# A change to a kernel

A Trainium2 kernel in raw Bass. Each change is traced through the code before it is run; then its result is given, and at the end why.

## The inputs

From the reference program:

~~~python
D_MODEL = 1024
BATCH = 1
SEQ = 256
DEPTH = 2
GRID_W = 64
CTX_LEN = 256
N_MIXERS = 2
MIXER_ATTN = 0
MIXER_POOL = 1
N_HEADS = 8
HEAD_DIM = 64
V_DIM = 2 * HEAD_DIM
QK_WIDTH = N_HEADS * 2 * HEAD_DIM
V_WIDTH = N_HEADS * V_DIM
ROPE_BASE = 10000.0
ROPE_PAIRS_PER_AXIS = HEAD_DIM // 4
POOL_WINDOWS = (2, 4, 8, 16)
N_POOL_GROUPS = len(POOL_WINDOWS)
POOL_GROUP = D_MODEL // N_POOL_GROUPS
D_FF = -(-8 * D_MODEL // (3 * 256)) * 256
Q_BLOCK = 128
ALPHA = (2.0 * DEPTH) ** 0.25
BETA = (8.0 * DEPTH) ** -0.25
LN_EPS = 1e-5
N_MOD = 6
N_ATTN_LAYERS = (DEPTH + 1) // 2
N_POOL_LAYERS = DEPTH // 2
DEPTH_2 = 1
NORM_EPS = 1e-6
REL_BUCKETS = 32
REL_MAX_DIST = 2048
A_HEADS = 8
A_IDX_HEADS = 4
A_IDX_DIM = 64
A_TOPK_MAX = 256
B_HEADS = 8
B_KV_HEADS = 2
B_GROUP = B_HEADS // B_KV_HEADS
B_CMP_LEN = 32
B_CMP_STRIDE = 16
B_SEL_LEN = 64
B_SEL_TOPK_MAX = 16
B_WINDOW = 512
B_Q_BLOCK = 64
C_GROUPS = ((128, 1), (512, 4), (2048, 16))
C_HEADS_PER_GROUP = 4
C_PAD = 2048
def setup_inputs(seed=0):
    out = dict(first_inputs(seed))
    for name, value in second_inputs(seed + 1).items():
        if name != "x":
            out[name + "_2"] = value
    return out
def setup_inputs(seed=0):
    import zlib
    import numpy as np
    out = dict(_drawn_inputs(seed))
    spreads = {}
    factors = {'b_mod': 4.26,
     'attn_lambda': 8.0,
     'attn_subln_g': 22.889,
     'pool_scale': 20.444,
     'qk_norm_g_2': 3.462}
    for name, (base, spread) in spreads.items():
        noise = np.random.default_rng([zlib.crc32(name.encode()), seed]).standard_normal(out[name].shape)
        drawn = base * np.exp(spread * noise) if base else spread * noise
        out[name] = jnp.asarray(drawn.astype(out[name].dtype))
    for name, factor in factors.items():
        out[name] = (out[name] * factor).astype(out[name].dtype)
    return out
~~~

## The kernel

This version passes the check below. Parts that the changes do not touch are left out, as marked.

~~~python
from contextlib import ExitStack
import numpy as np
import concourse.bass as bass
from concourse import mybir
F32 = mybir.dt.float32
F32R = mybir.dt.float32r
ALU = mybir.AluOpType
ACT = mybir.ActivationFunctionType
AX = mybir.AxisListType.X
P = 128
SEQ = 256
TT = SEQ // P
D = 1024
KC = D // P
NB = 512
PK = 4
HEADS = 8
HD = 64
# ... lines 19 to 21 left out
RMS_EPS = 1e-6
# ... lines 23 to 35 left out
Z_BLOCKS = [(512, 964), (1476, 1860), (1860, 2268), (964, 1476), (2268, 2780),
# ... lines 37 to 39 left out
N_CMP = (SEQ - CMP_LEN) // CMP_STRIDE + 1
C_GROUPS = ((128, 1), (512, 4), (2048, 16))
BUCKETS, MAX_DIST = 32, 2048
REL_HEADS = 28
# ... lines 44 to 46 left out
SS_AQ, SS_AK, SS_BQ, SS_KS, SS_KW, SS_CQ, SS_CK, SS_N = 0, 8, 9, 17, 19, 21, 33, 45
# ... lines 48 to 96 left out
        lo, hi = np.clip(t - w // 2, 0, SEQ), np.clip(t + w - w // 2, 0, SEQ)
# ... lines 98 to 103 left out
def w_panels(a):
    out = []
    def add(key, w, kg, chunks, lo, hi, at=None):
        at = kg * PK if at is None else at
        src = w[at * P:(at + chunks) * P, lo:hi].rearrange("(c p) n -> p c n", p=P)
        out.append((key, [(src, 0, hi - lo)], chunks, hi - lo))
    def ffn(name, w_in, w_out):
        for nb in range(FNB):
            for kg in range(2):
                rows = w_in[kg * PK * P:(kg + 1) * PK * P, :]
                parts = [(rows[:, h * D_FF + nb * 256:h * D_FF + nb * 256 + 256]
# ... lines 115 to 122 stand in the diff
        for nb in range(2):
            add(("wo", nb, kg), a["attn_w_o"][0], kg, PK, nb * NB, nb * NB + NB)
    ffn("ffn0", a["ffn_w_in"][0], a["ffn_w_out"][0])
    out.append((("pool", 0, 0), [(a["pool_w"][0].rearrange("g (c p) n -> p (g c) n", p=P), 0, 256)], 8, 256))
    ffn("ffn1", a["ffn_w_in"][1], a["ffn_w_out"][1])
    w_in = a["w_in_2"][0]
    for nb, (lo, hi) in enumerate(Z_BLOCKS[:Z_BESIDE]):
        for kg in range(2):
# ... lines 131 to 135 left out
    for kind, nb, br, kg in DENSE:
        key = dense_key(kind, nb, br) + (kg,)
# ... lines 138 to 144 left out
    for kg in range(2):
        for nb in range(2):
# ... lines 147 to 149 left out
def build(nc, a, out, scratch):
    panels = w_panels(a)
    panel_at = {key: i for i, (key, *_) in enumerate(panels)}
    with ExitStack() as ctx:
        def sb(name, cols, parts=P):
            return ctx.enter_context(nc.sbuf_tensor(name, [parts, cols], F32))
        def sem(name):
            return ctx.enter_context(nc.semaphore(name))
        def v3(ap, a_):
            return ap.rearrange("p (a b) -> p a b", a=a_)
        def parts(name, cols_, stack=ctx):
            return [stack.enter_context(nc.sbuf_tensor(f"{name}_{x}", [P, cols_], F32R)) for x in ("hi", "lo")]
# ... lines 162 to 165 left out
        with ExitStack() as shared:
            ff_parts = parts("ff", FC * SEQ, shared)
            shared.enter_context(nc.sbuf_tensor("between", [P, 12288 - 2 * FC * SEQ], F32))
            hc_lo = shared.enter_context(nc.sbuf_tensor("hc_lo", [P, KC * 2 * SEQ], F32R))
        with ExitStack() as shared:
            shared.enter_context(nc.sbuf_tensor("under_features", [P, TT * ZW], F32))
# ... lines 172 to 177 left out
        x_tok = sb("x_tok", TT * D)[:].rearrange("p (t n) -> p t n", t=TT)
        y_tok = sb("y_tok", TT * D)[:].rearrange("p (t n) -> p t n", t=TT)
# ... lines 180 to 194 left out
        small = sb("small", 368)
# ... lines 196 to 207 left out
        hT = [v3(p_[:], KC) for p_ in h_parts]
# ... lines 209 to 227 left out
        bias = v3(aux[:, 0:REL_HEADS * SEQ], REL_HEADS)
# ... lines 229 to 257 left out
        banks_raw = ctx.enter_context(nc.psum_tensor("bank", [P, 8 * NB], F32))
        psum = [banks_raw[:, NB * i:NB * i + NB] for i in range(8)]
        filled = [sem(f"bank_filled{i}") for i in range(8)]
        emptied = [sem(f"bank_emptied{i}") for i in range(8)]
        w_landed = [sem(f"w_landed{i}") for i in range(RING)]
        w_used = sem("w_used")
        w_hi, w_lo, w_lo_mix, h_hi = sem("w_hi_by_act"), sem("w_lo_by_dve"), sem("mix_lo_by_pool"), sem("h_hi_done")
        mod_landed = [sem(f"mod_landed{i}") for i in range(MODS)]
        mod_acc = sem("mod_acc")
        x_landed, ctx_landed, c_landed = sem("x_landed"), sem("ctx_landed"), sem("c_landed")
        table_landed, cols_landed, lam_landed = sem("table_landed"), sem("cols_landed"), sem("lam_landed")
        turn_landed, late_tokens = sem("rope_turn_landed"), sem("late_tokens_low")
        ln_landed, g_landed = sem("ln_landed"), {2: sem("g1_bias_landed"), 5: sem("g2_bias_landed")}
        lam_sum, lam_exp, gates_done = sem("lam_sum"), sem("lam_exp"), sem("gates_done")
        pair_hi = sem("pair_out_hi")
        rows_landed, poolm_landed, psc_landed = sem("rows_landed"), sem("pool_m_landed"), sem("pscale_landed")
        srow_done, srow_stored, bias_landed = sem("srow_done"), sem("srow_stored"), sem("bias_landed")
        consts_done, csil_done = sem("consts_done"), sem("csil_done")
        dve_step = sem("dve_step")
        rope_done, x_done, g1_used, g2_used, ln_used = (
            sem("rope_done"), sem("x_done"), sem("g1_used"), sem("g2_used"), sem("ln_rows_used"))
# ... lines 279 to 285 stand in the diff
        rel_used, l_done, exp2_done, p_done = (
            sem("rel_used"), sem("logits_done"), sem("exp2_done"), sem("p_done"))
        cmp_l_done, cmp_exp_done, cmp_p_done, spread_done, v_spread_done = (
            sem("cmp_logits_done"), sem("cmp_exp_done"), sem("cmp_p_done"), sem("spread_done"), sem("v_spread_done"))
        out_stored = sem("out_stored")
# ... lines 291 to 306 left out
        block = ctx.enter_context(nc.Block())
# ... lines 308 to 318 left out
        def wait_emptied(eng, key):
            b, n = where[key]
            eng.wait_ge(emptied[b], n)
# ... lines 322 to 329 left out
        def raw_panel(i):
            _, _, chunks, width = panels[i]
            return ring[i % RING][:, 0:chunks * width].rearrange("p (c n) -> p c n", c=chunks)
        def panel_part(i, x):
            _, _, chunks, width = panels[i]
# ... lines 335 to 350 left out
            def split_to(i):
                while nxt[0] <= min(i, len(panels) - 1):
                    if nxt[0] in ordinal:
                        one(nxt[0])
                    nxt[0] += 1
# ... lines 356 to 358 left out
        def last_panel(stage, nb):
            return max(i for i, (key, *_) in enumerate(panels) if key[:2] == (stage, nb))
# ... lines 361 to 370 left out
        def mod_half_panel(eng, m):
# ... lines 372 to 377 left out
            rows = a["w_mod"][l, :, comp * D:(comp + 1) * D].rearrange("(p j) n -> p j n", j=KC)
            eng.dma_start(modhalf[m % MODS], rows[:, j0:j0 + KC // 2, :]).then_inc(mod_landed[m % MODS], 16)
        def mod_is_row(comp):
            return comp in (2, 5, 6, 7, 8, 11)
        HALF_AT = {("ffn0", nb): m for nb, m in ((0, 8), (1, 9), (3, 10), (4, 11), (6, 12), (7, 13), (9, 14))}
# ... lines 383 to 389 stand in the diff
        NMIN, SUM0, SUM1, MIXED, HEAD = 176, 128, 144, 160, 184
        PAIRS = {"A": 4, "B": 4, "C": 2}
        UNITS2 = [(kind, qt, pr) for kind in "BCA" for qt in range(TT) for pr in range(PAIRS[kind])]
        SEGS = {"A": 1, "B": 2, "C": 3}
        O_BLOCK = {"A": 0, "B": 8, "C": 16}
        pieces = [panel + (tt,) for panel in DENSE for tt in range(TT)]
# ... lines 396 to 458 left out
        def _(pe):
# ... lines 460 to 469 left out
            def fills(ins, key):
                ins.then_inc(filled[where[key][0]], 1)
            def panel(key):
                i = panel_at[key]
                assert i == next_panel[0], key
                next_panel[0] += 1
                if i not in ordinal:
                    wait_landed(pe, i)
                    return [raw_panel(i)]
                wait_hi(pe, i)
                wait_lo(pe, i)
                return [panel_part(i, 0), panel_part(i, 1)]
            def mm(o, l, r, start, stop, **kw):
                return nc.tensor.matmul(o, l, r, start=start, stop=stop, **kw)
            def product(o, ls, rs_, start, stop, **kw):
                pairs = [(0, 0)] if len(ls) == 1 else [(0, 0), (0, 1), (1, 0)]
                for n, (x, y) in enumerate(pairs):
                    ins = mm(o, ls[x], rs_[y], start and n == 0, stop and n == len(pairs) - 1, **kw)
                return ins
            def release(key, ins, filled_key=None):
                if filled_key is None:
                    ins.then_inc(w_used, 1)
                    released[0] += 1
                    done[panel_at[key]] = (w_used, released[0])
                else:
                    b, n = where[filled_key]
                    done[panel_at[key]] = (filled[b], n)
            def gemm(stage, lhs, tts, nb, width, groups, inputs=lambda c: (), pool="gemm"):
# ... lines 498 to 520 stand in the diff
                            bank = psum[where[(stage, nb, tt)][0]]
                            for c in range(lo, hi):
# ... lines 523 to 532 stand in the diff
                        mod_sums(sums[kg])
            def transposes(key, sources, pool="gemm"):
                bank = take(key, pool)
# ... lines 536 to 538 left out
                fills(ins, key)
# ... lines 540 to 552 left out
            def mod_sums(comp):
                pe.wait_ge(mod_acc, 2 * turn_of[comp] + 2)
                if mod_is_row(comp):
                    for half in range(2):
                        bank = take(("mod", comp, half), "misc")
                        fills(mm(bank[:, :], ones[:, :], modacc[:, half, :], True, True), ("mod", comp, half))
                else:
                    bank = take(("mod", comp, 0), "misc")
                    for j in range(KC):
                        ins = mm(bank[:, j:j + 1], modacc_raw[:, j * P:(j + 1) * P], ones[:, 0:1], True, True)
# ... lines 563 to 570 stand in the diff
                        ins = nc.tensor.transpose(bank[:, tt * P:(tt + 1) * P], y_tok[:, tt, ch * P:(ch + 1) * P], ident)
                        if tt == TT - 1:
                            fills(ins, (stage, ch))
            def token_tile(x, c, tt):
                return [x_[:, c, tt * P:(tt + 1) * P] for x_ in x]
            def ffn(name):
                for nb in range(FNB):
# ... lines 578 to 595 stand in the diff
                gemm_by_tile(name + "_out", lambda tt, c: token_tile(ffT, c, tt), OUT_GROUPS,
                             lambda c: ((name, "u", c // 2),), {2: 8, 5: 10} if name == "ffn0" else {})
# ... lines 598 to 757 left out
            def wo(nb, kg, tt):
# ... lines 759 to 807 left out
            for nb in range(2):
                for tt in range(TT):
                    bank = take(("poolw", nb, tt))
                    for g in (2 * nb, 2 * nb + 1):
                        for c in range(2):
                            ins = mm(bank[:, (g % 2) * 256:(g % 2) * 256 + 256],
                                     pooledT[:, 2 * g + c, tt * P:(tt + 1) * P], w[:, 2 * g + c, :],
# ... lines 815 to 823 stand in the diff
                key = dense_key(kind, nb, br)
                if tt == 0:
                    dense_w[key] = panel(key + (kg,))
                if kg == 0:
                    take(key + (tt,), pool)
                width = Z_BLOCKS[nb][1] - Z_BLOCKS[nb][0] if kind == "z" else NB
                bank = psum[where[key + (tt,)][0]][:, 0:width]
                chunks = 2 if (kind, br) == ("branch", 2) else PK
                last = kind == "branch" or kg == 1
# ... lines 833 to 845 left out
            def scores2(u, pool):
# ... lines 847 to 849 left out
                banks = [take(("S2", u, i), pool) for i in range(4 if kind == "C" else 2)]
# ... lines 851 to 893 left out
            def cmp_scores():
                wait_emptied(pe, "kcT")
                banks = [take(("cmpS", half), "cmp") for half in range(2)]
# ... lines 897 to 968 left out
            for nb, (lo, hi) in enumerate(Z_BLOCKS[:Z_BESIDE]):
                gemm("z", lambda tt, c: token_tile(hT, c, tt), range(TT), nb, hi - lo, HALVES,
                     inputs=lambda c: (("z_h", c),), pool="z")
# ... lines 972 to 1008 left out
            def mixed_transposes(half):
                pe.wait_ge(mix_done, half + 1)
                for ch in range(PK * half, PK * half + PK):
                    transposes(("mixed", ch), [y_tok[:, tt, ch * P:(ch + 1) * P] for tt in range(TT)], "mixed")
            mixed_transposes(0)
# ... lines 1014 to 1020 stand in the diff
        def _(act):
            def split_hi(i):
                wait_hi_free(act, i)
                wait_landed(act, i)
                nc.scalar.activation(panel_part(i, 0), raw_panel(i), ACT.Copy).then_inc(w_hi, 1)
# ... lines 1026 to 1032 stand in the diff
            def shifted(shift, scale):
                return lambda ch: dict(bias=modcol[:, shift, ch:ch + 1], scale=modcol[:, scale, ch:ch + 1])
            def row_load(dst, src, sem_):
                act.dma_start(dst, src.partition_broadcast(P)).then_inc(sem_, 16)
            def bias_row(dst, l, comp, sem_):
                row_load(dst, a["b_mod"][l, comp * D:(comp + 1) * D], sem_)
# ... lines 1039 to 1047 left out
            act.dma_start(lam_in, a["attn_lambda"][0].partition_broadcast(P)).then_inc(lam_landed, 16)
            act.dma_start(big[:, 11776:12160], a["const_turn"]).then_inc(turn_landed, 16)
            act.wait_ge(c_landed, 32)
# ... lines 1051 to 1056 stand in the diff
                for part, slot in ((CONTEXT, 2), (LATENT, 0)):
                    kw = shifted(slot, slot + 1)(ch)
                    if ch % 2 == 0:
                        nc.scalar.activation(whole[:, ch, part], bank[:, part], ACT.Identity, **kw)
                    ins = nc.scalar.activation(hcT[0][:, ch, part], bank[:, part], ACT.Identity, **kw)
# ... lines 1062 to 1081 left out
            def query_copy(pr):
                empties(nc.scalar.activation(qT[:, 2 * pr:2 * pr + 2, :], v3(result(act, ("Q", pr))[:, :], 2), ACT.Copy,
                                             scale=-HD ** -0.5), ("Q", pr))
# ... lines 1085 to 1087 left out
            def exps(u):
# ... lines 1089 to 1094 left out
                if u in (8, 9):
                    act.wait_ge(var_done, u - 7)
                for m, dst in enumerate((prob[u % 8], tmp[:, u % 2, :])):
                    o = NMIN + 2 * (u % 4) + m
                    s = (SUM0, SUM1)[m] + u
                    empties(nc.scalar.activation(dst, result(act, ("S", u, m))[:, :], ACT.Exp,
                                                 bias=small[:, o:o + 1], scale=-1.0, accum_out=small[:, s:s + 1]),
# ... lines 1102 to 1104 left out
            def squares(g):
                bank = result(act, ("O", g))
                act.wait_ge(probs_done, 8 * (g // 2) + 8)
                nc.scalar.activation(tmp[:, g % 2, :], bank[:, :], ACT.Square).then_inc(sq_done, 1)
            def o_highs(hg):
                for pr in (2 * hg, 2 * hg + 1):
                    nc.scalar.activation(hT[0][:, 2 * pr:2 * pr + 2, :], v3(result(act, ("oT", pr))[:, :], 2), ACT.Copy,
                                         scale=cols[:, COL_SUB:COL_SUB + 1]).then_inc(h_hi, 1)
            def scores_out(hg):
                first = panel_at[("qkv", 4 + hg, 0)]
# ... lines 1115 to 1170 left out
            o_highs(1)
            for comp in range(2):
# ... lines 1173 to 1178 stand in the diff
            def ffn(name):
                for nb in range(FNB):
                    split_to(last_panel(name + "_in", nb) + 2)
# ... lines 1182 to 1185 left out
                    if name == "ffn1" and nb == 2:
                        ln_load(3)
                    bank = result(act, (name, "g", nb))
# ... lines 1189 to 1194 stand in the diff
            for ch in range(KC):
                empties(nc.scalar.activation(pooledT[:, ch, :], result(act, ("pl", ch))[:, 0:SEQ], ACT.Copy),
                        ("pl", ch))
            split_to(last_panel("pool", 0) + 2)
# ... lines 1199 to 1214 stand in the diff
                    src = v3(result(act, ("ft", b0))[:, 0:n * SEQ], n)
                    if b0 in FT_GAIN:
                        g = COL_QK + FT_GAIN[b0]
                        ins = nc.scalar.activation(ft[:, b0:b0 + n, :], src, ACT.Copy, scale=cols[:, g:g + 1])
                    else:
                        ins = nc.scalar.activation(ft[:, b0:b0 + n, :], src, ACT.Copy)
# ... lines 1221 to 1229 left out
            def z_tile(nb, tt):
# ... lines 1231 to 1233 left out
                if nb < len(Z_SQUARES):
# ... lines 1235 to 1237 left out
                    ins = nc.scalar.activation(z_sq[:, tt, 0:heads * HD], bank[:, at:at + heads * HD], ACT.Square,
                                               scale=rms_z[:, tt:tt + 1])
                empties(ins, ("z", nb, tt))
            def z_out(nb):
                if nb == 0:
                    act.wait_ge(rstd_done, ROOTS_BEFORE_Z)
# ... lines 1244 to 1253 left out
            def dense_out(piece):
# ... lines 1255 to 1257 left out
                if kind == "mix" and kg == 1:
                    at = MIX_Z[nb, br]
                    empties(nc.scalar.activation(z[:, tt, at:at + NB], result(act, ("mix", (nb, br), tt))[:, :], ACT.Tanh,
                                                 scale=rms_half[:, tt:tt + 1]), ("mix", (nb, br), tt))
# ... lines 1262 to 1264 left out
            def exps2(u):
# ... lines 1266 to 1269 left out
                n, width = (4, nk) if kind == "B" else (2, SEGS[kind] * nk)
                for i in range(n):
                    part = logits_of(u)[:, i * width:(i + 1) * width]
                    ins = nc.scalar.activation(part, part, ACT.Exp, bias=small[:, o + i:o + i + 1], scale=-1.0,
                                               accum_out=small[:, o + 4 + i:o + 5 + i])
                ins.then_inc(exp2_done, 1)
            def pair_out(u):
                key, at = out_group(u)
                if at == 3:
# ... lines 1279 to 1281 left out
                    nc.scalar.activation(dst, src, ACT.Copy, scale=0.5).then_inc(pair_hi, 1)
# ... lines 1283 to 1331 left out
            highs("mixed", hT[0], ACT.Copy, chunks=range(PK))
            for piece in DENSE_END[2:]:
# ... lines 1334 to 1340 stand in the diff
        @block.vector
        def _(dve):
            steps = [0]
            V = nc.vector
            def step(ins):
                ins.then_inc(dve_step, 1)
                steps[0] += 1
            def settle():
                dve.wait_ge(dve_step, steps[0])
            def split_lo(i):
                if not lo_by_pool[i]:
                    wait_hi(dve, i)
                    V.tensor_tensor(panel_part(i, 1), raw_panel(i), panel_part(i, 0).bitcast(F32), ALU.subtract)\
# ... lines 1354 to 1356 left out
            def lows(stage, dst, shift=None, scale=None, chunks=range(KC)):
                for ch in chunks:
                    bank = result(dve, (stage, ch))
# ... lines 1360 to 1366 stand in the diff
                    if shift is not None:
                        ins = V.tensor_tensor(dst[1][:, ch, :], full, hi, ALU.subtract)
                    elif scale is not None:
                        ins = V.scalar_tensor_tensor(dst[1][:, ch, :], bank[:, 0:SEQ], scale(ch), hi,
                                                     ALU.mult, ALU.subtract)
                    else:
                        ins = V.tensor_tensor(dst[1][:, ch, :], bank[:, 0:SEQ], hi, ALU.subtract)
# ... lines 1374 to 1435 left out
            def mod_product(m, js=range(KC // 2)):
                if js[0] == 0:
                    dve.wait_ge(mod_landed[m % MODS], 16 * (N_FIRST // MODS + m // MODS + 1))
                    if m == 0:
                        for n in (2, 3):
                            result(dve, ("modcol", n))
                    elif m % 2 == 0:
                        comp = COMPS[m // 2 - 1]
                        result(dve, ("mod", comp, 1 if mod_is_row(comp) else 0))
                w = modhalf[m % MODS]
                for j in js:
                    jj = (m % 2) * (KC // 2) + j
                    c = cs[:, 2 * jj:2 * jj + 1]
                    if jj == 0:
                        ins = V.tensor_scalar(modacc_raw[:, :], w[:, j, :], c, None, ALU.mult)
                    else:
                        settle()
                        if j == 0:
                            dve.wait_ge(mod_acc, m)
                        ins = V.scalar_tensor_tensor(modacc_raw[:, :], w[:, j, :], c, modacc_raw[:, :], ALU.mult, ALU.add)
                    if j < KC // 2 - 1:
                        step(ins)
                    else:
                        ins.then_inc(mod_acc, 1)
# ... lines 1460 to 1536 left out
            rstds, xns = [0], [0]
            def inverse_root():
                rstds[0] += 1
                dve.wait_ge(rstd_done, rstds[0])
            def head_var(g):
# ... lines 1542 to 1548 left out
                V.scalar_tensor_tensor(small[:, 40:44], ssq, 1.0 / P, eps, ALU.mult, ALU.add).then_inc(var_done, 1)
# ... lines 1550 to 1564 left out
            def maxima_and_mixes(hg):
                first = panel_at[("qkv", 4 + hg, 0)]
# ... lines 1567 to 1616 left out
            def residual_piece(stage, gate, nb, tt):
                sl = slice(nb * NB, nb * NB + NB)
                y = y_tok[:, tt, sl]
                empties(V.tensor_tensor(y, result(dve, (stage, nb, tt))[:, :], gate[:, sl], ALU.mult), (stage, nb, tt))
                wait_emptied(dve, (stage, nb, tt))
                step(V.scalar_tensor_tensor(y, x_tok[:, tt, sl], ALPHA, y, ALU.mult, ALU.add))
                settle()
                step(V.bn_stats(small[:, 100 + 12 * tt + 6 * nb:106 + 12 * tt + 6 * nb], y))
            def tile_stats(tt):
# ... lines 1626 to 1654 stand in the diff
                lows(stage, hT, shift, scale, range(PK, KC))
            def affine(dst, tt, gain_row, bias_row):
# ... lines 1657 to 1667 stand in the diff
                    if signal is None:
                        step(ins)
                    else:
                        ins.then_inc(signal, 1)
                settle()
                V.memset(small[:, 47:48], 0.0).then_inc(ln_used, 1)
            def fold_norm(slot, l):
                shift, scale = modcol[:, slot, :], modcol[:, slot + 1, :]
# ... lines 1676 to 1683 left out
            def fold_rows(half, t):
                sl = slice(half * NB, half * NB + NB)
                shift, scale = mod_rows[:, 0, sl], mod_rows[:, 1, sl]
# ... lines 1687 to 1693 left out
            def ffn(name):
                for nb in range(FNB):
# ... lines 1696 to 1711 left out
                    if (name, nb) in HALF_AT:
                        mod_product(HALF_AT[(name, nb)], range(KC // 4))
            fold_norm(4, 0)
            residual_stats("wo", g1row, g1_used, last_panel("wo", 1))
            lows_and_splits("ffn0_h", last_panel("wo", 1), mod_col(4), mod_col(5))
# ... lines 1717 to 1741 stand in the diff
                                            ALU.subtract, ALU.mult))
                settle()
            def pool_input(tt):
                hx = hx_tok[:, tt, :]
                V.scalar_tensor_tensor(hx, hx, rstd(tt), mod_rows[:, 0, :], ALU.mult, ALU.add).then_inc(hx_done, 1)
            split_to(last_panel("ffn0_out", 1))
# ... lines 1748 to 1767 left out
            residual_stats("poolw", g1row, g1_used, last_panel("pool", 0) + 1)
            lows_and_splits("ffn1_h", last_panel("pool", 0), mod_col(6), mod_col(7))
            x_from_normalised(2)
            ffn("ffn1")
            g1 = cols[:, COL_N1:COL_N1 + KC]
            step(V.tensor_tensor(ln_cols[:, 4, :], ln_cols[:, 4, :], g1, ALU.mult))
            step(V.tensor_tensor(ln_cols[:, 5, :], ln_cols[:, 5, :], g1, ALU.mult))
# ... lines 1775 to 1796 stand in the diff
                wait_emptied(dve, ("z", nb, 1))
            def head_sums(nb):
# ... lines 1799 to 1802 left out
            def mean_squares(nb, part):
                lo, hi = SS_PARTS[part]
                dve.wait_ge(z_sq_used, nb + 1)
                V.tensor_scalar(ss[:, :, lo:hi], ss[:, :, lo:hi], 1.0 / HD, RMS_EPS, ALU.mult, ALU.add)\
                    .then_inc(var_done, 1)
# ... lines 1808 to 1844 left out
            def compressed():
# ... lines 1846 to 1855 left out
                V.tensor_scalar(small[:, 24:26], small[:, 20:22], 1.0 / HD, RMS_EPS, ALU.mult, ALU.add)\
                    .then_inc(var_done, 1)
# ... lines 1858 to 1875 left out
            def compressed_scores():
                for half in range(2):
                    src = result(dve, ("cmpS", half))[:, 0:P].rearrange("p (t h n) -> p t h n", t=TT, h=4)
                    scale = rs[:, :, SS_BQ + half:SS_BQ + 8:2].unsqueeze(3).broadcast_to([P, TT, 4, N_CMP])
                    empties(V.tensor_tensor(cmp_heads[:, :, half::2, 0:N_CMP], src[:, :, :, 0:N_CMP], scale, ALU.mult),
                            ("cmpS", half))
            def compressed_logits():
# ... lines 1883 to 1891 left out
                V.tensor_tensor(cmp_heads, cmp_heads, over_cmp(c_max), ALU.subtract).then_inc(cmp_l_done, 1)
# ... lines 1893 to 2013 left out
            def weigh(u):
# ... lines 2015 to 2018 left out
                n, width = (4, nk) if kind == "B" else (2, SEGS[kind] * nk)
# ... lines 2020 to 2026 left out
                for i in range(n):
                    part = L[:, i * width:(i + 1) * width]
                    ins = V.tensor_scalar(part, part, f[:, i:i + 1], None, ALU.mult, ALU.add,
                                          accum_out=small[:, 58 + i:59 + i])
# ... lines 2031 to 2122 left out
            lows("mixed", hT, chunks=range(PK, KC))
            def residual(stage, nb, tt):
                x = x_tok[:, tt, nb * NB:nb * NB + NB]
                empties(V.tensor_tensor(x, x, result(dve, (stage, nb, tt))[:, :], ALU.add), (stage, nb, tt))
                wait_emptied(dve, (stage, nb, tt))
            last = last_panel("w_out", 1)
# ... lines 2129 to 2143 stand in the diff
            for nb in range(2):
                for tt in range(TT):
                    residual("ffn2_out", nb, tt)
        @block.gpsimd
        def _(pool):
# ... lines 2149 to 2157 left out
            def inverse_root(src, dst, exponent):
                roots[0] += 1
                pool.wait_ge(var_done, roots[0])
                nc.gpsimd.tensor_tensor(dst, src, exponent, ALU.pow).then_inc(rstd_done, 1)
            def head_roots(part):
                roots[0] += 1
                pool.wait_ge(var_done, roots[0])
# ... lines 2165 to 2170 left out
                ins.then_inc(rstd_done, 1)
# ... lines 2172 to 2189 left out
        @block.sync
        def _(sp):
            def row_load(dst, src, sem_):
                sp.dma_start(dst, src.partition_broadcast(P)).then_inc(sem_, 16)
            mod_first_panel(sp, 0)
            mod_first_panel(sp, 1)
# ... lines 2196 to 2202 stand in the diff
                if i == 2:
                    mod_first_panel(sp, 2)
# ... lines 2205 to 2217 left out
            for nb in range(2):
                for tt in range(TT):
                    wait_emptied(sp, ("ffn2_out", nb, tt))
                    half = slice(nb * NB, nb * NB + NB)
                    sp.dma_start(out[0, tt * P:(tt + 1) * P, half], x_tok[:, tt, half]).then_inc(out_stored, 16)
# ... lines 2223 to 2239 left out
~~~

## The check

Each version is built for the chip and then run in the instruction-level simulator with its race detector on. The run must end, and the outputs must be finite and agree with the reference within bounds. A version can fail by a data race, a semaphore race, a deadlock, NaN or inf, wrong values, a read of memory that it has not written, or a refusal by the build. The simulator fills memory that was never written with NaN and refuses most reads of bytes that still belong to an earlier tile. The race detector takes semaphore waits and drains, with what follows from them, as order. Queue order serves between TensorE's matmuls and transposes, except in the row-tile case below; on another engine it does not order a compute instruction's write after an earlier compute instruction's read, whatever the distance. It also counts as data races, when nothing orders them, two engines on one PSUM bank and 32-partition quadrant, reads included; two matmuls from different row tiles of one tiling mode into one bank and quadrant; and two Pool instructions in which different Q7 cores both read or both write the same 16 partitions, the cores being counted from each operand's start partition. A wait on an engine's compute instruction covers its earlier compute instructions. Most reads of SBUF or PSUM bytes last written under another tensor's name are refused, padding included.

## Change 1, to the kernel above

~~~diff
--- before.py
+++ after.py
@@ -115,8 +115,11 @@
                           .rearrange("(c p) n -> p c n", p=P), h * 256, 256) for h in range(2)]
                 out.append(((name + "_in", nb, kg), parts, PK, 512))
         for kg, (lo, hi) in enumerate(OUT_GROUPS):
-            for nb in range(2):
-                add((name + "_out", nb, kg), w_out, kg, hi - lo, nb * NB, nb * NB + NB, lo)
+            if hi - lo <= PK // 2:
+                add((name + "_out", 0, kg), w_out, kg, hi - lo, 0, 2 * NB, lo)
+            else:
+                for nb in range(2):
+                    add((name + "_out", nb, kg), w_out, kg, hi - lo, nb * NB, nb * NB + NB, lo)
     for nb, kg in QKV_ORDER:
         add(("qkv", nb, kg), a["attn_w_qkv"][0], kg, PK, nb * NB, nb * NB + NB)
     for kg in range(2):
@@ -279,7 +282,7 @@
         var_done, rstd_done = sem("var_done"), sem("rstd_done")
         nmax_done, probs_done, o_done = sem("nmax_done"), sem("probs_done"), sem("o_done")
         sq_done, hx_done, mix_done = sem("sq_done"), sem("hx_done"), sem("mix_done")
-        ssq_done = sem("x_squares_done")
+        ssq_done, y_centred = sem("x_squares_done"), sem("y_centred_by_act")
         xn_done, dup_done, k_normed = sem("xn_done"), sem("dup_done"), sem("k_normed")
         z_sq_used = sem("z_squares_used")
         xc_done, ckd_done = sem("xc_done"), sem("ckd_done")
@@ -383,7 +386,8 @@
         HALF_AT.update({("ffn1", 1): 18, ("ffn1", 2): 19})
         COMP_AT = {("ffn0", 0): 9, ("ffn0", 3): 5, ("ffn0", 6): 6, ("ffn0", 9): 7, ("ffn1", 4): 11}
         N_SMALL_LOADS = len(small_loads)
-        ROOTS_BEFORE_Z = 13
+        ROOTS_BEFORE_TILES, ROOTS_BEFORE_Z = 4, 13
+        neg_mean = small[:, 28:29]
         UNITS0 = [(hg, qt, j) for hg in range(2) for qt in range(TT) for j in range(4)]
         def probs_turned(u):
             return aT[:, u % 2, :] if u < 10 else prob[(u - 2) % 8]
@@ -498,23 +502,33 @@
                 banks = {tt: take((stage, nb, tt), pool) for tt in tts}
                 last = groups[-1][1] - 1
                 for kg, (lo, hi) in enumerate(groups):
+                    w = panel((stage, nb, kg))
                     if nb == 0:
-                        for key in inputs(hi - 1):
-                            wait_emptied(pe, key)
-                    w = panel((stage, nb, kg))
-                    for tt in tts:
                         for c in range(lo, hi):
-                            ins = product(banks[tt][:, 0:width], lhs(tt, c), [x[:, c - lo, :] for x in w],
-                                          c == 0, c == last)
-                        if hi - 1 == last:
-                            fills(ins, (stage, nb, tt))
+                            for key in inputs(c):
+                                wait_emptied(pe, key)
+                            for tt in tts:
+                                ins = product(banks[tt][:, 0:width], lhs(tt, c), [x[:, c - lo, :] for x in w],
+                                              c == 0, c == last)
+                                if c == last:
+                                    fills(ins, (stage, nb, tt))
+                    else:
+                        for tt in tts:
+                            for c in range(lo, hi):
+                                ins = product(banks[tt][:, 0:width], lhs(tt, c), [x[:, c - lo, :] for x in w],
+                                              c == 0, c == last)
+                            if hi - 1 == last:
+                                fills(ins, (stage, nb, tt))
                     release((stage, nb, kg), ins, (stage, nb, tts[-1]) if hi - 1 == last else None)
             def gemm_by_tile(stage, lhs, groups, inputs, sums={}, pool="gemm", early=None):
                 last = groups[-1][1] - 1
                 for kg, (lo, hi) in enumerate(groups):
                     final = hi - 1 == last
+                    both = (stage, 1, kg) not in panel_at
                     for nb in range(2):
-                        w = panel((stage, nb, kg))
+                        if nb == 0 or not both:
+                            w = panel((stage, nb, kg))
+                        cut = slice(nb * NB, nb * NB + NB) if both else slice(0, NB)
                         for tt in range(TT):
                             if kg == 0:
                                 take((stage, nb, tt), pool)
@@ -523,10 +537,11 @@
                                 if nb == 0 and tt == 0:
                                     for key in inputs(c):
                                         wait_emptied(pe, key)
-                                ins = product(bank, lhs(tt, c), [x[:, c - lo, :] for x in w], c == 0, c == last)
+                                ins = product(bank, lhs(tt, c), [x[:, c - lo, cut] for x in w], c == 0, c == last)
                             if final:
                                 fills(ins, (stage, nb, tt))
-                        release((stage, nb, kg), ins, (stage, nb, TT - 1) if final else None)
+                        if nb == 1 or not both:
+                            release((stage, 0 if both else nb, kg), ins, (stage, nb, TT - 1) if final else None)
                         if early is not None and (kg, nb) == (0, 0):
                             early()
                     if kg in sums:
@@ -563,8 +578,9 @@
                     fills(ins, ("mod", comp, 0))
             def x_transposes_by_tile(stage, version):
                 for tt in range(TT):
-                    pe.wait_ge(xn_done, version + tt + 1)
                     for ch in range(KC):
+                        if ch % PK == 0:
+                            pe.wait_ge(xn_done, version + 1 + (1 + ch // PK if tt else 0))
                         if tt == 0:
                             take((stage, ch), "gemm" if ch < 6 else "misc")
                         bank = psum[where[(stage, ch)][0]]
@@ -578,18 +594,26 @@
                     banks = [take((name, "g", nb)), take((name, "u", nb))]
                     for kg in range(2):
                         w = panel((name + "_in", nb, kg))
-                        for half in range(2):
-                            for s in range(2):
-                                for c in range(PK):
-                                    if nb == 0 and half == 0 and s == 0:
-                                        wait_emptied(pe, (name + "_h", kg * PK + c))
-                                    lo = half * 256 + s * P
-                                    ins = product(banks[half][:, s * 256:s * 256 + 256],
-                                                  [x[:, c, lo:lo + P] for x in w],
-                                                  [x[:, kg * PK + c, :] for x in hT], kg == 0 and c == 0 and s == 0,
-                                                  kg == 1 and c == PK - 1, skip_group_check=True)
-                            if kg == 1:
-                                fills(ins, (name, "gu"[half], nb))
+                        def block(half, s, c):
+                            lo = half * 256 + s * P
+                            return product(banks[half][:, s * 256:s * 256 + 256], [x[:, c, lo:lo + P] for x in w],
+                                           [x[:, kg * PK + c, :] for x in hT], kg == 0 and c == 0 and s == 0,
+                                           kg == 1 and c == PK - 1, skip_group_check=True)
+                        if (nb, kg) == (0, 0):
+                            for c in range(PK):
+                                wait_emptied(pe, (name + "_h", c))
+                                for half in range(2):
+                                    for s in range(2):
+                                        ins = block(half, s, c)
+                        else:
+                            for half in range(2):
+                                for s in range(2):
+                                    for c in range(PK):
+                                        if nb == 0 and half == 0 and s == 0:
+                                            wait_emptied(pe, (name + "_h", kg * PK + c))
+                                        ins = block(half, s, c)
+                                if kg == 1:
+                                    fills(ins, (name, "gu"[half], nb))
                         release((name + "_in", nb, kg), ins, (name, "u", nb) if kg == 1 else None)
                     if (name, nb) in COMP_AT:
                         mod_sums(COMP_AT[(name, nb)])
@@ -815,9 +839,9 @@
                                      c == 0, c == 1)
                     fills(ins, ("poolw", nb, tt))
             release(("pool", 0, 0), ins, ("poolw", 1, TT - 1))
-            x_transposes_by_tile("ffn1_h", 2)
+            x_transposes_by_tile("ffn1_h", 3)
             ffn("ffn1")
-            x_transposes_by_tile("z_h", 4)
+            x_transposes_by_tile("z_h", 6)
             dense_w = {}
             def dense_piece(piece, pool):
                 kind, nb, br, kg, tt = piece
@@ -1014,7 +1038,7 @@
             dense_piece(DENSE_END[-1], "mixA")
             gemm_by_tile("w_out", lambda tt, c: token_tile(hT, c, tt), HALVES, lambda c: (("mixed", c),), pool="mixA",
                          early=lambda: mixed_transposes(1))
-            x_transposes_by_tile("ffn2_h", 6)
+            x_transposes_by_tile("ffn2_h", 9)
             ffn("ffn2")
             assert next_panel[0] == len(panels)
         @block.scalar
@@ -1026,7 +1050,7 @@
             split_to = splitter(split_hi)
             def highs(stage, dst, func, kw=lambda ch: {}, chunks=range(KC)):
                 for ch in chunks:
-                    if func == ACT.Identity and ch % 2 == 0:
+                    if func == ACT.Identity and ch % 2:
                         nc.scalar.activation(lat_whole[:, ch, :], result(act, (stage, ch))[:, 0:SEQ], func, **kw(ch))
                     nc.scalar.activation(dst[:, ch, :], result(act, (stage, ch))[:, 0:SEQ], func, **kw(ch))\
                         .then_inc(h_hi, 1)
@@ -1051,6 +1075,14 @@
             nc.scalar.activation(cs[:, 0:16].rearrange("p (j c) -> p c j", c=2), cs_in, ACT.Silu).then_inc(csil_done, 1)
             act.wait_ge(lam_sum, 1)
             nc.scalar.activation(lam[:, 2:4], lam[:, 0:2], ACT.Exp).then_inc(lam_exp, 1)
+            centred = [0]
+            def normalise_first(n):
+                act.wait_ge(rstd_done, ROOTS_BEFORE_TILES + 2 * n + 1)
+                y = y_tok[:, 0, :]
+                nc.scalar.activation(y, y, ACT.Identity, bias=neg_mean).then_inc(y_centred, 1)
+                centred[0] += 1
+                act.wait_ge(y_centred, centred[0])
+                nc.scalar.activation(y, y, ACT.Copy, scale=small[:, 32:33]).then_inc(xn_done, 1)
             CONTEXT, LATENT = slice(0, SEQ), slice(SEQ, 2 * SEQ)
             def high_tokens(ch):
                 bank = result(act, ("pre", ch))
@@ -1173,6 +1205,8 @@
                 bias_row(mod_rows[:, comp, :], 1, comp, rows_landed)
             act.dma_start(pool_m, a["const_pool"].rearrange("p (a b) -> p a b", a=TT * 4)).then_inc(poolm_landed, 16)
             row_load(pscale, a["pool_scale"][0], psc_landed)
+            split_to(last_panel("wo", 1) + 1)
+            normalise_first(0)
             split_to(last_panel("wo", 1) + 2)
             def gain(col):
                 return lambda ch: dict(scale=cols[:, col + ch:col + ch + 1])
@@ -1189,6 +1223,9 @@
                     if nb >= 2:
                         wait_emptied(act, (name, "u", nb - 2))
                     empties(nc.scalar.activation(tmp[:, nb % 2, :], bank[:, :], ACT.Silu), (name, "g", nb))
+                split_to(last_panel(name + "_out", 1) + 1)
+                if name == "ffn1":
+                    normalise_first(3)
                 split_to(last_panel(name + "_out", 1) + 2)
             highs("ffn0_h", hT[0], ACT.Identity, shifted(4, 5))
             ffn("ffn0")
@@ -1199,16 +1236,16 @@
             act.wait_ge(g2_used, 1)
             bias_row(g2row, 1, 5, g_landed[5])
             ln_load(2)
+            normalise_first(2)
             highs("ffn1_h", hT[0], ACT.Identity, shifted(6, 7))
             ffn("ffn1")
-            def sum_squares(n):
-                for tt in range(TT):
-                    act.wait_ge(x_done, n + tt + 1)
-                    nc.scalar.activation(y_tok[:, tt, :], x_tok[:, tt, :], ACT.Square,
-                                         accum_out=small[:, 20 + tt:21 + tt]).then_inc(ssq_done, 1)
             highs("z_h", hT[0], ACT.Identity, lambda ch: dict(bias=ln_cols[:, 5, ch:ch + 1],
                                                               scale=ln_cols[:, 4, ch:ch + 1]))
-            sum_squares(0)
+            split_to(last_panel("z", 0) + 1)
+            for tt in range(TT):
+                act.wait_ge(x_done, tt + 1)
+                nc.scalar.activation(y_tok[:, tt, :], x_tok[:, tt, :], ACT.Square,
+                                     accum_out=small[:, 20 + tt:21 + tt]).then_inc(ssq_done, 1)
             def features(*firsts):
                 for b0 in firsts:
                     n = 1 if b0 in (4, 7) else 2
@@ -1334,7 +1371,12 @@
                 next_high(piece)
             highs("mixed", hT[0], ACT.Copy, chunks=range(PK, KC))
             split_to(last_panel("w_out", 1) + 1)
-            sum_squares(TT)
+            for nb in range(2):
+                for tt in range(TT):
+                    wait_emptied(act, ("w_out", nb, tt))
+                    half = slice(nb * NB, nb * NB + NB)
+                    nc.scalar.activation(y_tok[:, tt, half], x_tok[:, tt, half], ACT.Square,
+                                         accum_out=small[:, 20 + 2 * nb + tt:21 + 2 * nb + tt]).then_inc(ssq_done, 1)
             split_to(last_panel("w_out", 1) + 2)
             highs("ffn2_h", hT[0], ACT.Copy, gain(COL_N2))
             ffn("ffn2")
@@ -1360,7 +1402,7 @@
                     highs[0] += 1
                     dve.wait_ge(h_hi, highs[0])
                     full = lat_whole[:, ch, :]
-                    if shift is not None and ch % 2:
+                    if shift is not None and ch % 2 == 0:
                         step(V.tensor_scalar(full, bank[:, 0:SEQ], scale(ch), shift(ch), ALU.mult, ALU.add))
                         settle()
                     hi = dst[0][:, ch, :].bitcast(F32)
@@ -1626,29 +1668,33 @@
                 settle()
                 step(V.bn_aggr(small[:, 124 + 2 * tt:126 + 2 * tt], small[:, 100 + 12 * tt:112 + 12 * tt]))
                 settle()
+                if tt == 0:
+                    step(V.tensor_scalar(neg_mean, mean(0), -1.0, None, ALU.mult))
+                    settle()
                 V.tensor_scalar(small[:, 24 + tt:25 + tt], small[:, 125 + 2 * tt:126 + 2 * tt], LN_EPS, None, ALU.add)\
                     .then_inc(var_done, 1)
             def residual_stats(stage, gate, used, last):
                 split_to(last)
                 residual_piece(stage, gate, 0, 0)
                 residual_piece(stage, gate, 0, 1)
-                split_to(last + 1)
                 residual_piece(stage, gate, 1, 0)
                 tile_stats(0)
                 residual_piece(stage, gate, 1, 1)
                 tile_stats(1)
                 V.memset(small[:, 47:48], 0.0).then_inc(used, 1)
-                for tt in range(TT):
-                    inverse_root()
-                    normalise(tt)
+                inverse_root()
+                inverse_root()
+                normalise_second()
+                split_to(last + 1)
             def mean(tt):
                 return small[:, 124 + 2 * tt:125 + 2 * tt]
             def rstd(tt):
                 return small[:, 32 + tt:33 + tt]
-            def normalise(tt):
-                V.tensor_scalar(y_tok[:, tt, :], y_tok[:, tt, :], mean(tt), rstd(tt),
-                                ALU.subtract, ALU.mult).then_inc(xn_done, 1)
-                xns[0] += 1
+            def normalise_second():
+                for half in range(2):
+                    y = y_tok[:, 1, half * NB:half * NB + NB]
+                    V.tensor_scalar(y, y, mean(1), rstd(1), ALU.subtract, ALU.mult).then_inc(xn_done, 1)
+                xns[0] += 3
             def lows_and_splits(stage, last, shift, scale):
                 lows(stage, hT, shift, scale, range(PK))
                 split_to(last + 2)
@@ -1657,11 +1703,13 @@
                 step(V.scalar_tensor_tensor(dst, y_tok[:, tt, :], mean(tt), gain_row, ALU.subtract, ALU.mult))
                 settle()
                 return V.scalar_tensor_tensor(dst, dst, rstd(tt), bias_row, ALU.mult, ALU.add)
-            def x_from_normalised(ln, signal=None):
+            def x_from_normalised(ln, signal=None, between=None):
                 dve.wait_ge(xn_done, xns[0])
                 dve.wait_ge(ln_landed, 32 * (ln + 1))
                 for tt in range(TT):
                     step(V.tensor_tensor(x_tok[:, tt, :], y_tok[:, tt, :], ln_rows[:, 0, :], ALU.mult))
+                if between is not None:
+                    between()
                 for tt in range(TT):
                     settle()
                     ins = V.tensor_tensor(x_tok[:, tt, :], x_tok[:, tt, :], ln_rows[:, 1, :], ALU.add)
@@ -1717,25 +1765,25 @@
             x_from_normalised(0)
             ffn("ffn0")
             first = panel_at[("ffn0_out", 0, 0)]
+            split_to(first + 1)
+            mod_product(15, range(2))
             split_to(first + 2)
-            mod_product(15, range(2))
-            split_to(first + 3)
             mod_product(15, range(2, 4))
             for half in range(2):
-                split_to(first + 4 + half)
+                split_to(first + 3 + half)
                 step(fold_rows(half, tmp[:, 0, :]))
                 settle()
-            split_to(first + 6)
+            split_to(first + 5)
             mod_finish(8)
             wait_mod(8)
             dve.wait_ge(psc_landed, 16)
             step(V.tensor_tensor(g1row, g1row, pscale, ALU.mult))
             mod_product(16, range(2))
+            split_to(first + 6)
+            mod_product(16, range(2, 4))
             split_to(first + 7)
-            mod_product(16, range(2, 4))
+            mod_product(17, range(2))
             split_to(first + 8)
-            mod_product(17, range(2))
-            split_to(first + 9)
             mod_product(17, range(2, 4))
             def pool_gain(tt):
                 step(V.scalar_tensor_tensor(hx_tok[:, tt, :], y_tok[:, tt, :], mean(tt), mod_rows[:, 1, :],
@@ -1775,22 +1823,27 @@
             residual_stats("ffn1_out", g2row, g2_used, last_panel("ffn1_out", 1))
             lows_and_splits("z_h", last_panel("ffn1_out", 1), lambda ch: ln_cols[:, 5, ch:ch + 1],
                             lambda ch: ln_cols[:, 4, ch:ch + 1])
-            x_from_normalised(3, x_done)
+            x_from_normalised(3, x_done, lambda: split_to(last_panel("z", 0) + 1))
             def mean_square(n):
                 dve.wait_ge(ssq_done, n)
                 V.tensor_scalar(small[:, 24:26], small[:, 20:22], 1.0 / D, RMS_EPS, ALU.mult, ALU.add)\
                     .then_inc(var_done, 1)
                 inverse_root()
-            split_to(last_panel("z", 0) + 1)
             mean_square(TT)
             step(V.tensor_scalar(rms_half, rms_z, 0.5, None, ALU.mult))
-            def rms_mean(n, tt):
-                dve.wait_ge(ssq_done, n + tt + 1)
-                V.tensor_scalar(small[:, 24 + tt:25 + tt], small[:, 20 + tt:21 + tt], 1.0 / D, RMS_EPS, ALU.mult, ALU.add)\
-                    .then_inc(var_done, 1)
+            def rms_first_half(tt):
+                dve.wait_ge(ssq_done, TT + tt + 1)
+                step(V.tensor_scalar(small[:, 26 + tt:27 + tt], small[:, 20 + tt:21 + tt], 1.0 / D, RMS_EPS,
+                                     ALU.mult, ALU.add))
+            def rms_mean(tt):
+                dve.wait_ge(ssq_done, 2 * TT + tt + 1)
+                settle()
+                V.scalar_tensor_tensor(small[:, 24 + tt:25 + tt], small[:, 22 + tt:23 + tt], 1.0 / D,
+                                       small[:, 26 + tt:27 + tt], ALU.mult, ALU.add).then_inc(var_done, 1)
             def rms_tile(tt):
                 inverse_root()
-                V.tensor_scalar(y_tok[:, tt, :], x_tok[:, tt, :], rstd(tt), None, ALU.mult).then_inc(xn_done, 1)
+                for sl in (slice(0, NB), slice(NB, D)) if tt else (slice(0, D),):
+                    V.tensor_scalar(y_tok[:, tt, sl], x_tok[:, tt, sl], rstd(tt), None, ALU.mult).then_inc(xn_done, 1)
             def after_block(nb):
                 split_to(z_ahead(nb))
                 wait_emptied(dve, ("z", nb, 0))
@@ -2129,15 +2182,15 @@
             split_to(last)
             residual("w_out", 0, 0)
             residual("w_out", 0, 1)
+            rms_first_half(0)
+            rms_first_half(1)
+            residual("w_out", 1, 0)
+            rms_mean(0)
+            residual("w_out", 1, 1)
+            rms_tile(0)
+            rms_mean(1)
+            rms_tile(1)
             split_to(last + 1)
-            for tt in range(TT):
-                residual("w_out", 1, tt)
-                V.memset(small[:, 47:48], 0.0).then_inc(x_done, 1)
-                if tt == 0:
-                    rms_mean(TT, 0)
-            rms_tile(0)
-            rms_mean(TT, 1)
-            rms_tile(1)
             lows_and_splits("ffn2_h", last, None, gain(COL_N2))
             ffn("ffn2")
             split_to(last_panel("ffn2_out", 1))
@@ -2196,7 +2249,7 @@
             sp.dma_start(x_tok, a["x"][0].rearrange("(t p) d -> p t d", p=P)).then_inc(x_landed, 16)
             sp.dma_start(y_tok, a["ctx"][0].rearrange("(t p) d -> p t d", p=P)).then_inc(ctx_landed, 16)
             halves_before = {RING: [0], 5: [1], 6: [2], 7: [3], 10: [4, 5], 11: [6], 12: [7], 15: [8], 17: [9], 24: [10],
-                             26: [11], 30: [12], 32: [13], 36: [14], 38: [15], 42: [16], 44: [17], 49: [18], 51: [19]}
+                             26: [11], 30: [12], 32: [13], 36: [14], 38: [15], 41: [16], 43: [17], 48: [18], 50: [19]}
             for i, (key, srcs, chunks, width) in enumerate(panels):
                 for m in halves_before.get(i, []):
                     mod_half_panel(sp, m)
~~~

### Trace

1. Hunks, in order.
- `w_panels`: an out-group of at most two chunks becomes one panel of width 1024.
- New semaphore `y_centred`. New names `ROOTS_BEFORE_TILES = 4` and `neg_mean = small[:, 28:29]`.
- `gemm`: for nb 0 the loop is chunk-outer, with a wait per chunk.
- `gemm_by_tile`: a merged panel is cut by `cut` and released once.
- `x_transposes_by_tile`: waits on `xn_done` at ch 0 and 4; versions 2/4/6 become 3/6/9.
- PE `ffn`: first half-group is chunk-outer.
- `highs`/`lows`: the parity of `lat_whole` is swapped.
- ACT: `normalise_first` on tile 0, called with 0, 3 and 2; squares per half for w_out.
- DVE: `tile_stats` writes `neg_mean`; `normalise_second`; `between`; split offsets; `rms_first_half`, `rms_mean`, `rms_tile`.
- SP: `halves_before` indices.

2. Panels. The merged panel is 2 chunks × 1024 = 2048 columns, equal to the 4 × 512 of other panels. The splits shift from `first + 2` to `first + 1` at once and the SP indices from 42 on drop by one, so one small group exists and it is the first of `OUT_GROUPS` (definition left out). Thus `last_panel(name + "_out", 1)` still finds the last panel. In `gemm_by_tile`, `both` is true there: `panel` is called at nb 0, kept for nb 1, and `release((stage, 0, kg))` comes once at nb 1. The order assert `i == next_panel[0]` holds.

3. Does the chunk-outer order in PE `ffn` break accumulation? At kg 0, c 0, each bank gets s=0 with start true and then s=1 with start false. The start clears the whole bank's bits, so s=1 overwrites its own columns, as the Trainium skill's PSUM page describes. No second start falls in that bank. `gemm` at nb 0 has one group per bank and fills each at `c == last`. Both are sound.

4. Parity swap. ACT writes `lat_whole` for odd ch before the `h_hi` increment of that ch. DVE waits `h_hi`, then itself computes the even ones. The conditions `ch % 2` and `ch % 2 == 0` are complementary, so every `full` has a writer before its read.

5. Roots. `normalise_first(n)` waits `rstd_done >= 4 + 2n + 1`: 5, 9 and 11 for n = 0, 2, 3. Two roots per stage (wo 5 and 6, ffn0_out 7 and 8, poolw 9 and 10, ffn1_out 11 and 12), then the z root as 13, agree with `ROOTS_BEFORE_Z` 13. `neg_mean` is written and settled before the `var_done` increment, so the Pool root that ACT waits on covers it. Its rewrite in the next stage follows `dve.wait_ge(xn_done, xns[0])`. Other users of column 28, if any, are in lines left out.

6. ACT's two passes over `y_tok[:, 0, :]`: the first increments `y_centred`, and `act.wait_ge(y_centred, centred[0])` orders the second behind it. A bias pointer and a scale pointer are legal on ACT.

7. Now the signal itself. Who raises `xn_done` in stage wo, from 0? ACT raises it once for tile 0: `nc.scalar.activation(y, y, ACT.Copy, scale=small[:, 32:33]).then_inc(xn_done, 1)`. DVE raises it twice, for the two halves of tile 1: `V.tensor_scalar(y, y, mean(1), rstd(1), ...).then_inc(xn_done, 1)`. PE reads it with `pe.wait_ge(xn_done, version + 1 + (1 + ch // PK if tt else 0))`: tt 0 waits 1 (at ch 0 and 4), tt 1 waits 2 at ch 0 and 3 at ch 4. The intended meaning is that count 1 is tile 0 from ACT, 2 is DVE's first half, 3 its second.

8. Is DVE's first increment ordered after ACT's? DVE's sequence in `residual_stats` after `tile_stats(1)` is: the memset, `inverse_root()`, `inverse_root()`, `normalise_second()`. The two waits are `rstd_done` 5 and 6, raised by Pool. Nothing in `normalise_second` waits on `y_centred` or `xn_done`; `y_centred` is waited on only by ACT in the printed lines. ACT starts after `rstd_done` 5, but also after `split_to(last_panel("wo", 1) + 1)`, and makes two passes of 1024 columns. DVE's half of 512 may finish first. The engines have their own streams and meet only at semaphores.

9. Could something close it from PE's side? `take((stage, ch), ...)` concerns banks, not `y_tok`. The wait for tt 0 is satisfied at count 1 by either ACT's tile 0 or DVE's half 0. If DVE came first, PE would transpose `y_tok[:, 0, :]` while ACT still writes it. At tt 1, count 2 can be met by both DVE halves without ACT, or by ACT and one half. Only count 3 is unambiguous, and the two earlier waits precede it. In the old code both increments came from DVE in order, so count 1 meant tile 0. The ambiguity returns at poolw (version 3) and ffn1_out (version 6). It holds on every schedule as a missing order, whichever engine happens to arrive first.

10. Downstream use: `dve.wait_ge(xn_done, xns[0])` with xns 3, 6, 9 waits for all three and is fine. Version 9 for `ffn2_h` has only DVE increments: `rms_tile(0)` once, `rms_tile(1)` twice, in order.

11. w_out tail. `ssq_done` is 2 after z; the half squares give 3 and 4 for nb 0, 5 and 6 for nb 1. `rms_first_half` waits 3 and 4, `rms_mean` 5 and 6. Columns 20 to 23 are written by ACT before those counts, and 26 and 27 by a step closed by `settle()`. ACT's `wait_emptied` on w_out follows DVE's add. `rms_tile(tt)` overwrites `y_tok` tile tt only after both of its squares are counted. These agree.

12. Deadlock. In wo ACT splits through `last + 1` before waiting on the root; DVE's path to the root needs only `split_to(last)`. For z, ACT's `split_to(last_panel("z", 0) + 1)` precedes its `x_done` wait, and DVE's matching split sits in `between`. No cycle shows in the printed lines.

13. Ranking. The one fault is `xn_done`, raised by ACT and DVE with no order between them while PE waits for an intermediate count. Its consequence is an unordered PE read of `y_tok` tile 0, but the immediate form is a wait that different increments can meet, first at `ffn0_h`. A semaphore race is the forecast, with a report as a data race on `y_tok` as the nearest alternative.

Verdict before the run: it fails with a semaphore race (chance of passing: 5 in 100).

### Result

The version failed with a semaphore race.

~~~text
SemaphoreRace: DVE (I-9494) increments semaphore 167:xn_done from 1 to 2 and is not ordered after PE (I-1303)'s wait for it >= 1, which can be met by Activation (I-7990) (incremented it to 1) and also by this update: on hardware the wait may pass after either.
~~~

## Trying a fix

Step 8 found this: DVE's half increment takes `xn_done` from 1 to 2, unordered after PE's wait for 1, which Activation met. Separate counts keep the engines parallel: ACT's passes on `y_centred`, DVE's on `xn_done`, with `x_from_normalised` waiting for both. The two later stages need it too.

~~~diff
--- before.py
+++ after.py
@@ -581,5 +581,10 @@
                     for ch in range(KC):
                         if ch % PK == 0:
-                            pe.wait_ge(xn_done, version + 1 + (1 + ch // PK if tt else 0))
+                            if version < 6 and tt == 0:
+                                pe.wait_ge(y_centred, version + 2)
+                            elif version < 6:
+                                pe.wait_ge(xn_done, version + 1 + ch // PK)
+                            else:
+                                pe.wait_ge(xn_done, version + 1 + (1 + ch // PK if tt else 0))
                         if tt == 0:
                             take((stage, ch), "gemm" if ch < 6 else "misc")
@@ -840,7 +845,7 @@
                     fills(ins, ("poolw", nb, tt))
             release(("pool", 0, 0), ins, ("poolw", 1, TT - 1))
-            x_transposes_by_tile("ffn1_h", 3)
+            x_transposes_by_tile("ffn1_h", 2)
             ffn("ffn1")
-            x_transposes_by_tile("z_h", 6)
+            x_transposes_by_tile("z_h", 4)
             dense_w = {}
             def dense_piece(piece, pool):
@@ -1039,5 +1044,5 @@
             gemm_by_tile("w_out", lambda tt, c: token_tile(hT, c, tt), HALVES, lambda c: (("mixed", c),), pool="mixA",
                          early=lambda: mixed_transposes(1))
-            x_transposes_by_tile("ffn2_h", 9)
+            x_transposes_by_tile("ffn2_h", 6)
             ffn("ffn2")
             assert next_panel[0] == len(panels)
@@ -1081,7 +1086,7 @@
                 y = y_tok[:, 0, :]
                 nc.scalar.activation(y, y, ACT.Identity, bias=neg_mean).then_inc(y_centred, 1)
-                centred[0] += 1
-                act.wait_ge(y_centred, centred[0])
-                nc.scalar.activation(y, y, ACT.Copy, scale=small[:, 32:33]).then_inc(xn_done, 1)
+                centred[0] += 2
+                act.wait_ge(y_centred, centred[0] - 1)
+                nc.scalar.activation(y, y, ACT.Copy, scale=small[:, 32:33]).then_inc(y_centred, 1)
             CONTEXT, LATENT = slice(0, SEQ), slice(SEQ, 2 * SEQ)
             def high_tokens(ch):
@@ -1695,5 +1700,5 @@
                     y = y_tok[:, 1, half * NB:half * NB + NB]
                     V.tensor_scalar(y, y, mean(1), rstd(1), ALU.subtract, ALU.mult).then_inc(xn_done, 1)
-                xns[0] += 3
+                xns[0] += 2
             def lows_and_splits(stage, last, shift, scale):
                 lows(stage, hT, shift, scale, range(PK))
@@ -1706,4 +1711,5 @@
             def x_from_normalised(ln, signal=None, between=None):
                 dve.wait_ge(xn_done, xns[0])
+                dve.wait_ge(y_centred, xns[0])
                 dve.wait_ge(ln_landed, 32 * (ln + 1))
                 for tt in range(TT):
~~~

Each semaphore now has one raising engine. PE waits for `y_centred` 2, 4, 6 on tile 0 and for `xn_done` 1 to 6 on tile 1's halves; `ffn2_h` then uses 7, 8, 9. The DVE wait on `y_centred` also guards `neg_mean` and the next writes of `y_tok`. The risks are a left-out user of `xn_done`, the left-out first call's version, likely 0, and a fault hidden behind this early stop. A pass is likelier than not. Chance of passing: 77 in 100.

The patched version passed the check.

The pass confirms that separate counts close the race in all three stages and that no other fault stops the check. It also bears out the guess that the left-out first call starts at version 0 and that no left-out line needs the old counts. The patched version was not run on a chip. This is a cure: ACT and DVE keep their overlap and no part of the change is given up. No printed place is left to mend.

## Why change 1 failed

For a wait for at least a count that the waiter does not yet know reached, on a semaphore raised by 1 each time as here, an increment that the wait did not count is safe only when it is ordered after the wait, or after the increments that the wait counted. DVE's was ordered after neither. In the original kernel DVE alone made both increments of a stage, in program order.

A chip could be harmed: the Trainium skill's architecture overview says that engines run in parallel and meet only through semaphores, so PE could transpose tile 0 while ACT still writes it (not run).

The trace in hindsight. Steps 7 to 9 decided it, and they hold. Recounted, the root waits 5, 9 and 11, the failing version's `xns` values 3, 6 and 9, and the square counts 3 to 6 of step 11 hold as well. Step 2 rested on the unprinted `OUT_GROUPS`, and step 5 left other users of column 28 open. The patched version keeps both unchanged, so under this check they are settled, as are the parity swap of step 4 and the split order of step 12.

To carry over. When part of a job moves to another engine but keeps incrementing the old semaphore, list every engine that raises it and ask, for each count waited on, whether every increment that the wait does not count is ordered after the wait or after the increments that it counts.
